# A change to a kernel

A Trainium2 kernel in raw Bass. Each change is traced through the code before it is run; then its result is given, and at the end why.

## The inputs

From the reference program:

~~~python
D_MODEL = 1024
BATCH = 1
SEQ = 256
DEPTH = 1
GDN_HEAD_K = 128
GDN_HEAD_V = 128
GDN_HEADS = D_MODEL // GDN_HEAD_V
GDN_CONV = 4
GDN_CHUNK = 64
GDN_QK_DIM = GDN_HEADS * GDN_HEAD_K
GDN_V_DIM = GDN_HEADS * GDN_HEAD_V
GDN_CONV_DIM = 2 * GDN_QK_DIM + GDN_V_DIM
ATT_HEAD_DIM = 128
ATT_HEADS = D_MODEL // ATT_HEAD_DIM
ATT_KV_HEADS = 2
ATT_Q_DIM = ATT_HEADS * ATT_HEAD_DIM
ATT_KV_DIM = ATT_KV_HEADS * ATT_HEAD_DIM
IDX_HEADS = 8
IDX_DIM = 64
TOPK_MAX = 256
Q_BLOCK = 128
ROPE_THETA = 500000.0
ROPE_FRACTION = 4
D_FF = 4 * D_MODEL
EPS = 1e-6
IN_SPLITS = (GDN_CONV_DIM, GDN_V_DIM, GDN_HEADS, GDN_HEADS,
             ATT_Q_DIM, ATT_KV_DIM, ATT_KV_DIM,
             IDX_HEADS * IDX_DIM, IDX_DIM, IDX_HEADS,
             D_MODEL, D_MODEL)
IN_PROJ_DIM = (GDN_CONV_DIM + GDN_V_DIM + 2 * GDN_HEADS + ATT_Q_DIM + 2 * ATT_KV_DIM
               + IDX_HEADS * IDX_DIM + IDX_DIM + IDX_HEADS + 2 * D_MODEL)
CHUNK = 64
HEAD_DIM = 64
N_RET_HEADS = 8
def setup_inputs(seed=0):
    out = dict(first_inputs(seed))
    for name, value in second_inputs(seed + 1).items():
        if name != "x":
            out[name + "_2"] = value
    return out
def setup_inputs(seed=0):
    import zlib
    import numpy as np
    out = dict(_drawn_inputs(seed))
    spreads = {}
    factors = {'gdn_norm_g': 7.23,
     'q_norm_g': 8.0,
     'k_norm_g': 8.0,
     'norm_mlp_g': 2.917,
     'g_mix_2': 4.637,
     'g_ret_out_2': 8.0,
     'g_fox_q_2': 8.0,
     'g_fox_k_2': 8.0,
     'g_xattn_2': 8.0,
     'g_mem_2': 8.0,
     'g_xq_2': 8.0,
     'g_xk_2': 8.0,
     'g_ffn_2': 15.438}
    for name, (base, spread) in spreads.items():
        noise = np.random.default_rng([zlib.crc32(name.encode()), seed]).standard_normal(out[name].shape)
        drawn = base * np.exp(spread * noise) if base else spread * noise
        out[name] = __import__('jax').numpy.asarray(drawn.astype(out[name].dtype))
    for name, factor in factors.items():
        out[name] = (out[name] * factor).astype(out[name].dtype)
    return out
~~~

## The kernel

This version passes the check below. Parts that the changes do not touch are left out, as marked.

~~~python
from contextlib import ExitStack
import concourse.bass as bass
from concourse import mybir
F32 = mybir.dt.float32
F32R = mybir.dt.float32r
ALU = mybir.AluOpType
ACT = mybir.ActivationFunctionType
AX_X = mybir.AxisListType.X
P = 128
SEQ = 256
NT = SEQ // P
D = 1024
KT = D // P
EPS = 1e-6
NCOL = 512
CK = 4
SLOTS = 4
DFF = 4096
# ... lines 19 to 29 left out
C_ID, C_ONES, C_CUM, C_ZERO, C_TRI, C_TRIX, C_NEG, C_LEV = 0, 128, 256, 384, 512, 640, 768, 896
# ... lines 31 to 68 left out
def retention_weights():
    import numpy as np
    w = np.zeros((P, 8 * 384), np.float32)
    s, t = np.arange(SEQ)[:, None], np.arange(SEQ)[None, :]
# ... lines 73 to 79 left out
def build(nc, x_in, norm_mix_g, w_in, conv_w, a_log, dt_bias, gdn_norm_g, q_norm_g, k_norm_g, w_out,
# ... lines 81 to 84 left out
    with ctx:
        def sb(name, shape, dt=F32, stack=None):
            return (stack or ctx).enter_context(nc.sbuf_tensor(name, shape, dt))
        named = {}
        def sem(name):
            if name not in named:
                named[name] = ctx.enter_context(nc.semaphore(name))
            return named[name]
        blocks = []
        def segment(name, w, first, widths, kt=KT):
            start = len(blocks)
            for width in widths:
                chunk0 = blocks[-1]["chunk0"] + blocks[-1]["chunks"] if blocks else 0
                blocks.append(dict(seg=name, w=w, col=first, n=width, kt=kt, chunk0=chunk0, chunks=-(-kt // CK)))
                first += width
# ... lines 100 to 106 left out
        B_O = segment("out", w_out[0], 0, [512] * 2)
        B_UP = segment("up", w_mlp_up[0], 0, [512] * 8)
        B_DN = segment("down", w_mlp_down[0], 0, [512] * 2, kt=DFF // P)
# ... lines 110 to 113 left out
        B_XO = segment("xo", w_xo_2[0], 0, [512] * 2)
        B_GU = len(blocks)
        for c in range(0, DFF2, 512):
            n = min(512, DFF2 - c)
            segment("gate2", w_gate_2[0], c, [n])
            segment("up2", w_up_2[0], c, [n])
        B_D2 = segment("down2", w_down_2[0], 0, [512] * 2, kt=DFF2 // P)
        B_END = len(blocks)
        EARLY = [B_O + 1, B_DN + 1, B_O2 + 1, B_XO + 1, B_D2 + 1]
        V_QG, V_KG, V_GN, V_DT, V_AL, V_BF, V_FQ, V_FK, V_XQ, V_XK, V_RO = 0, 128, 256, 384, 392, 400, 408, 472, 536, 792, 1048
        V_N = V_RO + NCOL
        with nc.sbuf_tensor("raw", [P, SLOTS, CK, NCOL], F32) as raw:
# ... lines 126 to 133 stand in the diff
        cw = sb("cw", [P, 4, 24])
        vec = sb("vec", [P, V_N])
        sm = sb("sm", [P, 640])
        ident = cst[:, C_ID:C_ID + P]
# ... lines 138 to 143 stand in the diff
        def root(name):
            return ROOTS.index(name) + 1
        MIXER = 24800
        a1 = ExitStack()
        ar = sb("mix1", [P, MIXER], F32, a1)
        a1.close()
# ... lines 150 to 156 stand in the diff
        a3.close()
        a4 = ExitStack()
        h2_hi = sb("h2_hi", [P, DFF2 // P, SEQ], F32R, a4)
        h2_lo = sb("h2_lo", [P, DFF2 // P, SEQ], F32R, a4)
        hid2 = sb("hid2", [P, NT, NCOL], F32, a4)
        sg2 = sb("sg2", [P, 2, NT, NCOL], F32, a4)
        a4.close()
        def view(base, at, *shape):
            n = 1
            for s in shape:
                n *= s
            v = base[:, at:at + n]
# ... lines 169 to 179 left out
        ZG = view(ar, 10416, NT, D)
        OA = view(ar, 12464, NT, 8, 128)
        TMP = view(ar, 14512, 2, NCOL)
        YT = view(ar, 15536, 24, SEQ)
# ... lines 184 to 186 left out
        qT = view(ar, 15536, 8, SEQ)
        kT = view(ar, 17584, 2, SEQ)
        iqT = view(ar, 18096, 4, SEQ)
        ikT = view(ar, 19120, SEQ)
        IKD = view(ar, 19376, NT, 2, 64)
        SC = view(ar, 19632, NT, SEQ)
        BIAS = view(ar, 20144, NT, SEQ)
        RT = view(ar, 20656, 4, NT * 160)
        RTI = view(ar, 21936, 4, NT * 72)
        RL = view(ar, 22512, 8, SEQ)
# ... lines 197 to 218 left out
        def st(at, n):
            return sm[:, at:at + n]
        SS, RS = st(0, 12), st(12, 12)
        HRS, QRS = st(24, 2), st(26, 2)
        SSA, RNA = st(28, 20), st(48, 20)
        IWS = st(68, 16)
        MX8 = st(84, 16)
        NEGM, SUMS, RSUM = st(100, 32), st(132, 32), st(164, 32)
        GA_, BT = st(196, 16), st(212, 16)
        SP = st(228, 48)
        GC = st(276, 32)
        EG, ED = st(340, 16), st(356, 16)
        KDF, BRK = st(372, 8), st(404, 16)
        RNE, VRK = st(308, 16), st(324, 16)
        SSK, RQK = st(420, 32), st(452, 32)
        SSO, RSO = st(484, 16), st(500, 16)
        FSQ, FQ = SP[:, 0:16], SP[:, 16:32]
        MHALF = st(540, 64)
        FL = st(608, 16).rearrange("p (t h) -> p t h", t=2)
        SSF, RNF = SSK, RQK
# ... lines 239 to 245 stand in the diff
        MG2 = view(ar2, 10256, NT, D)
        MEM = view(ar2, 12304, NT, D)
        T0 = 14352
        RT2 = view(ar2, T0, 4, NT * 512)
        rqT = view(ar2, T0, 4, SEQ)
        rkT = view(ar2, T0 + 1024, 4, SEQ)
        PT2 = view(ar2, T0 + 2048, 3072)
        RSQ = view(ar2, T0 + 1024, NT, NCOL)
        TG = view(ar2, 23632, NT, NCOL)
        SQR = view(ar2, 21584, NT, 16, 64)
        QA = view(ar2, 19472, NT, 8, 66)
        KA = view(ar2, 20528, NT, 8, 66)
        qaT = view(ar2, T0, 8, SEQ)
        kaT = view(ar2, T0 + 2048, 8, SEQ)
# ... lines 260 to 265 left out
        xqT = view(ar2, T0, 8, SEQ)
        xkT = view(ar2, T0 + 2048, 8, SEQ)
# ... lines 268 to 277 left out
        def at(base, step, i):
            return base if i is None else base + step * i
        def chunk_shape(b, c):
            return min(CK, blocks[b]["kt"] - CK * c), blocks[b]["n"]
        BY_POOL = {(b, 1) for b in (B_Q + 4, B_Q + 5)} | {(b, c) for b in range(B_GB + 1, B_Z + 2) for c in range(2)} | {(B_D2, 1)}
        assert all(c < blocks[b]["chunks"] for b, c in BY_POOL)
        def block_columns(b):
            first = blocks[b]["col"] - (A0 if blocks[b]["seg"] == "a" else 2048)
            return slice(first, first + blocks[b]["n"])
        def pool_chunk(b, c):
            return (b, c) in BY_POOL
        def low_parts(b, c):
            mine = pool_chunk(b, c)
            return sum(pool_chunk(e, d) == mine for e in range(b + 1) for d in range(blocks[e]["chunks"]) if (e, d) <= (b, c))
# ... lines 292 to 295 left out
        def half_bank(bank, lv):
            return bank[:, 0:SEQ].rearrange("p (a m h) -> p a m h", a=4, h=1 << lv)
# ... lines 298 to 300 left out
        def _(sp):
            def load(b, c, i=None):
# ... lines 303 to 305 left out
                if n >= SLOTS:
                    sp.wait_ge(sem("mm_done"), at(n - SLOTS + 1, 4, i))
# ... lines 308 to 325 left out
            for q in range(4):
                c, j = divmod(q, 2)
                cols = slice(SEQ * q, SEQ * q + SEQ)
                sp.dma_start(x[:, :, cols], x_in[0].rearrange("(t p) d -> p t d", p=P)[:, :, cols]).then_inc(sem(f"x_in{q}"), 16)
                src = blocks[0]["w"][2 * P * q:2 * P * q + 2 * P, blocks[0]["col"]:blocks[0]["col"] + NCOL]
                sp.dma_start(raw[:, c, 2 * j:2 * j + 2, :], src.rearrange("(k p) n -> p k n", p=P))\
                    .then_inc(sem(f"loaded{c}" if j else f"first{c}"), 16)
            b = 0
            while b < B_END:
                pairs = 0
                while (b >= 2 and b + 2 * pairs + 1 < B_END
                       and all(blocks[b + 2 * pairs + j]["seg"] == blocks[b]["seg"] and blocks[b + 2 * pairs + j]["n"] == NCOL
                               and blocks[b + 2 * pairs + j]["chunks"] == 2 for j in range(2))):
                    pairs += 1
                if pairs >= 2:
                    with sp.Fori(0, pairs) as i:
# ... lines 342 to 345 left out
                else:
                    for c in range(0 if b else 2, blocks[b]["chunks"]):
# ... lines 348 to 356 left out
        def _(pe):
            act_w = (s_hi, s_lo)
            def mm(b, i=None, stat=act_w, turned=None, hidden=None, quarters=None):
                blk = blocks[b]
                pairs = range(blk["kt"] // 2) if quarters is None else quarters
                if b >= 2 and pairs[0] == 0:
                    pe.wait_ge(sem("ev0"), at(b - 1, 2, i))
                    pe.wait_ge(sem("ev1"), at(b - 1, 2, i))
                for pair in pairs:
                    c = 2 * pair // CK
                    n = blk["chunk0"] + c
                    kn, width = chunk_shape(b, c)
                    if b == 0:
                        pe.wait_ge(sem("split_lo" if pair % 2 else "first_lo"), c + 1)
                    elif 2 * pair == CK * c:
                        pe.wait_ge(sem("split_lo_pool" if pool_chunk(b, c) else "split_lo"), at(low_parts(b, c), 4, i))
# ... lines 373 to 379 stand in the diff
                        o = G[b % 2][t][:, 0:width]
                        hi, lo = (s[:, kt, P * t:P * t + P] for s in stat)
                        wh, wl = (s[:, n % SLOTS, kt - CK * c, 0:width] for s in (w_hi, w_lo))
                        nc.tensor.matmul(o, hi, wh, start=kt == 0, stop=False)
                        nc.tensor.matmul(o, hi, wl, start=False, stop=False)
                        last = nc.tensor.matmul(o, lo, wh, start=False, stop=kt == blk["kt"] - 1)
                        if early and t == 0 and kt == blk["kt"] - 1:
                            last.then_inc(sem("first_tile"), 1)
                    if kt == CK * c + kn - 1:
                        last.then_inc(sem("mm_done"), 1)
            def turn(src, waits, banks=range(4)):
                for q in banks:
                    for s, v in waits(q):
                        pe.wait_ge(sem(s), v)
                    for kk in range(2):
                        for t in range(NT):
                            last = nc.tensor.transpose(M[q][:, (2 * kk + t) * P:(2 * kk + t + 1) * P], src(2 * q + kk, t), ident)
                    last.then_inc(sem("turn_pe"), 1)
            def xtile(kt, t):
                return x[:, t, P * kt:P * kt + P]
            def spin(n):
                for _ in range(n):
                    nc.tensor.matmul(G[1][0][:, :], idle[:, 0:P], idle[:, P:P + NCOL], start=True, stop=True)
# ... lines 403 to 405 left out
            nc.tensor.transpose(M[0][:, 0:8], hidden_rows[0:8, :], ident[0:8, 0:8]).then_inc(sem("vec_pe"), 1)
            turn(xtile, lambda q: [(f"x_in{q}", 16), ("vec_dve", 1)], banks=range(2))
            spin(2)
            mm(B_A, turned=4, quarters=[0])
            turn(xtile, lambda q: [(f"x_in{q}", 16)], banks=range(2, 4))
            mm(B_A, turned=4, quarters=[1, 2, 3])
            for k in range(1, 5):
                mm(B_A + k)
                if k == 3:
                    pe.wait_ge(sem("rows_in"), 16 * 6)
                    nc.tensor.transpose(M[0][:, 0:48], hidden_rows[0:48, :], ident[0:48, 0:48])
                    nc.tensor.transpose(M[0][:, 128:224], conv_rows[0:96, :], ident[0:96, 0:96]).then_inc(sem("vec_pe"), 1)
            mm(B_Q)
            def operands(banks):
                for e in banks:
                    if e >= 3:
                        pe.wait_ge(sem("relu"), 6)
# ... lines 423 to 425 left out
                    for j in range(1 if e == 2 else 2):
                        for t in range(NT):
# ... lines 428 to 432 left out
                            last = nc.tensor.transpose(o[:, (2 * j + t) * P:(2 * j + t + 1) * P], src, ident)
# ... lines 434 to 438 left out
            for t in range(NT):
                for par in (0, 1) if t == 0 else (1, 0):
                    for q in range(4):
                        bank = par if t == 0 else 2 * par + q // 2
                        if t == 1 and par == 0 and q % 2 == 0:
                            pe.wait_ge(sem("relu"), 2)
# ... lines 445 to 458 left out
            def attention(work, queries, keys, values, width, exps, exps_turned):
# ... lines 460 to 473 left out
                def turned(k):
# ... lines 475 to 503 left out
            pe.wait_ge(sem("relu"), 6)
# ... lines 505 to 510 left out
            pe.wait_ge(sem("ev0"), B_Q + 6)
            pe.wait_ge(sem("ev1"), B_Q + 6)
# ... lines 513 to 579 left out
            for k, lv in enumerate(LEVELS):
# ... lines 581 to 592 left out
                if lv != LEVELS[-1]:
                    if k == 0:
                        pe.wait_ge(sem("base_even"), 8 * NB)
                    for u in range(4):
                        pe.wait_ge(sem("inv_xt"), 4 * k + u + 1)
                        for q in range(4):
                            last = nc.tensor.transpose(M[u][:, P * q:P * q + P], XT[:, 4 * u + q, :], ident)
# ... lines 600 to 612 left out
            mm(B_GA + 1, quarters=[1])
# ... lines 614 to 637 left out
                    last = nc.tensor.matmul(M[half][:, P * q:P * q + P], YT[:, h, P:2 * P], ST[:, h, :], start=True, stop=True)
                last.then_inc(sem("o_pe"), 1)
            for half in range(2):
                pe.wait_ge(sem("st_v"), half + 1)
                for q in range(4):
                    h = 4 * half + q
                    last = nc.tensor.matmul(M[2 + half][:, P * q:P * q + P], QK[:, 8 + h, :], UV[:, 1, h, :], start=True, stop=True)
                last.then_inc(sem("o_pe"), 1)
            mm(B_GA + 1, quarters=[2, 3])
            for half in range(2):
                turn(lambda kt, t: O1[:, t, kt, :], lambda q: [("o_done", 1 + q // 2)], banks=range(2 * half, 2 * half + 2))
# ... lines 649 to 681 stand in the diff
            for e in range(4):
                for j in range(2):
                    for t in range(NT):
                        c = (RQ if e < 2 else RK) + P * (2 * (e % 2) + j)
                        last = nc.tensor.transpose(M[e][:, (2 * j + t) * P:(2 * j + t + 1) * P], P2R[:, t, c:c + P], ident)
                last.then_inc(sem("retT"), 1)
            mm(B_2 + 4)
            mm(B_2 + 5)
            pe.wait_ge(sem("ret_act"), 2)
            pe.wait_ge(sem("ret_dve"), 2)
# ... lines 692 to 720 left out
            turn(lambda kt, t: MEM[:, t, P * kt:P * kt + P], lambda q: [("ret_oc", q - 1)] if q >= 2 else [])
            mm(B_KV, turned=20)
            mm(B_KV + 1, quarters=[0])
# ... lines 724 to 727 left out
            mm(B_KV + 1, quarters=[1, 2, 3])
# ... lines 729 to 751 left out
            turn(xtile, lambda q: [("ev0", B_O2 + 1 + q // 2), ("ev1", B_O2 + 1 + q // 2), ("turn_lo", 24)])
            def cross_operands(banks):
                for e in banks:
                    if e >= 4:
                        pe.wait_ge(sem("xT_act" if e % 2 == 0 else "xT_dve"), (e - 4) // 2 + 1)
                        pe.wait_ge(sem("ev0"), B_XQ + 1 + (e - 4) // 2)
                        pe.wait_ge(sem("ev1"), B_XQ + 1 + (e - 4) // 2)
# ... lines 759 to 783 left out
            turn(xtile, lambda q: [("ev0", B_XO + 1 + q // 2), ("ev1", B_XO + 1 + q // 2), ("turn_lo", 32)])
            def hidden2(p, i=None, q_n=2):
                pe.wait_ge(sem("hid2_sq"), at(p + 1, 1, i))
                for q in range(q_n):
                    if p >= 1 or i is not None:
                        pe.wait_ge(sem("hid2_lo"), at(2 * (p - 1) + q + 1, 2, i))
# ... lines 790 to 811 left out
        def _(act):
# ... lines 813 to 818 left out
            def split(b, c, i=None):
                n = blocks[b]["chunk0"] + c
                kn, width = chunk_shape(b, c)
                act.wait_ge(sem(f"loaded{n % SLOTS}"), at(16 * (n // SLOTS + 1), 16, i))
                nc.scalar.activation(w_hi[:, n % SLOTS, 0:kn, 0:width], raw[:, n % SLOTS, 0:kn, 0:width], ACT.Copy)\
                    .then_inc(sem("split_hi"), 1)
            def begin(b, i=None):
                for c in range(2, blocks[b]["chunks"]):
                    split(b, c, i)
                if b + 1 < B_END:
                    for c in range(2):
                        split(b + 1, c, i)
            def mm_finished(b, i=None):
                act.wait_ge(sem("mm_done"), at(blocks[b]["chunk0"] + blocks[b]["chunks"], 4, i))
            def project(b, dst, scale, i=None):
                mm_finished(b, i)
                nc.scalar.activation(dst, G[b % 2][0][:, 0:blocks[b]["n"]], ACT.Copy, scale=scale).then_inc(sem("ev0"), 1)
# ... lines 836 to 851 left out
            act.dma_start(ident, consts[:, C_ID:C_ID + P]).then_inc(sem("ident_in"), 16)
            act.dma_start(hidden_rows[0:8, :], norm_mix_g[0].rearrange("(k p) -> k p", p=P)).then_inc(sem("ident_in"), 16)
            for q in range(4):
                c, j = divmod(q, 2)
                act.wait_ge(sem(f"loaded{c}" if j else f"first{c}"), 16)
# ... lines 857 to 872 left out
            act.wait_ge(sem("ev1"), 5)
            act.wait_ge(sem("ev0"), 5)
# ... lines 875 to 897 left out
            nc.scalar.activation(RL[:, 0:8:2, 0:P], M[0].rearrange("p (a b) -> p a b", a=4), ACT.Relu).then_inc(sem("relu"), 1)
            act.wait_ge(sem("scores"), 2)
            nc.scalar.activation(RL[:, 1:8:2, 0:P], M[1].rearrange("p (a b) -> p a b", a=4), ACT.Relu).then_inc(sem("relu"), 1)
            begin(B_Q + 2)
            act.wait_ge(sem("acc"), 1)
            for n, (bank, h0) in enumerate(((2, 1), (3, 5), (0, 0), (1, 4))):
                act.wait_ge(sem("scores"), 3 + n)
                nc.scalar.activation(RL[:, h0:h0 + 3:2, :], M[bank].rearrange("p (a b) -> p a b", a=2), ACT.Relu).then_inc(sem("relu"), 1)
# ... lines 906 to 941 left out
            def taken_back(e):
# ... lines 943 to 945 left out
                bank = M[3]
# ... lines 947 to 955 left out
            for e in range(13):
# ... lines 957 to 964 left out
                if e >= 1:
                    act.wait_ge(sem("conv_dve"), e)
                    bank = M[(e - 1) % 3].rearrange("p (a b) -> p a b", a=2)
                    nc.scalar.activation(bank, YT[:, 2 * e - 2:2 * e, :], ACT.Tanh, scale=0.5).then_inc(sem("conv_tanh"), 1)
                if e in (4, 8):
                    b = B_GB + (e == 8)
                    for t in range(NT):
                        gate(b, G[b % 2][t][:, :], t, HRS[:, t:t + 1]).then_inc(sem("gb_tanh"), 1)
# ... lines 973 to 987 left out
            for u in range(4):
                act.wait_ge(sem("gdn_kq"), u + 1)
                for q in range(4):
                    n = 4 * u + q
                    ins = nc.scalar.activation(QK[:, n, :], M[(u + 2) % 4][:, P * q:P * q + P], ACT.Copy, scale=RQK[:, 16 + n:17 + n])
# ... lines 993 to 999 left out
            for k, lv in enumerate(LEVELS):
                for u in range(4):
# ... lines 1002 to 1004 left out
                    nc.scalar.activation(blocks_of(PS[:, 4 * u:4 * u + 4, :], lv, 0), half_bank(M[u], lv), ACT.Copy).then_inc(sem("inv_pc"), 1)
                if lv != LEVELS[-1]:
                    for u in range(4):
# ... lines 1008 to 1011 left out
                        nc.scalar.activation(old, new, ACT.Copy).then_inc(sem("inv_x"), 1)
                        if lv == 4 and u < 2:
                            gate(B_GA, TMP[:, u], u, HRS[:, u:u + 1], []).then_inc(sem(f"ev{u}"), 1)
            for half in range(2):
# ... lines 1016 to 1018 left out
                nc.scalar.activation(WT[:, 4 * half:4 * half + 4, :], M[half].rearrange("p (a b) -> p a b", a=4), ACT.Copy, scale=-1.0).then_inc(sem("gdn_wc"), 1)
            for half in range(2):
                act.wait_ge(sem("st_kv"), half + 1)
                nc.scalar.activation(ST[:, 4 * half:4 * half + 4, :], M[2 + half].rearrange("p (a b) -> p a b", a=4), ACT.Copy).then_inc(sem("st_new"), 1)
            def output_squares(t):
                for h in range(8):
                    ins = nc.scalar.activation(junk[:, P * h:P * h + P], O1[:, t, h, :], ACT.Square, accum_out=SSO[:, 8 * t + h:8 * t + h + 1])
                ins.then_inc(sem("o_sq"), 1)
            for half in range(2):
                act.wait_ge(sem("o_pe"), half + 1)
                sig(nc.scalar.activation(O1[:, 0, 4 * half:4 * half + 4, :], M[half].rearrange("p (a b) -> p a b", a=4), ACT.Copy), "o_copied")
            own("o_copied")
            act.wait_ge(sem("back_act"), 8)
            output_squares(0)
            act.wait_ge(sem("o_sq"), 1)
            act.wait_ge(sem("o_raw"), 2)
            output_squares(1)
            for t in range(NT):
                gate(B_GA + 1, TMP[:, t], t, HRS[:, t:t + 1], [("gate_used", 1)]).then_inc(sem(f"ev{t}"), 1)
            act.wait_ge(sem("o_sq"), 2)
            turn_hi()
            begin(B_O)
            begin(B_O + 1)
            turn_hi(NORMS["mlp"])
# ... lines 1043 to 1068 stand in the diff
            turn_hi(NORMS["mix2"])
            act.wait_ge(sem("ev0"), B_2)
            act.wait_ge(sem("ev1"), B_2)
            act.dma_start(WR, ret_w).then_inc(sem("ret_w_in"), 16)
            act.dma_start(MEM, mem_2[0].rearrange("(t p) d -> p t d", p=P)).then_inc(sem("mem_in"), 16)
            squares(2, x)
            act.wait_ge(sem("root"), root("mix2"))
            rs2 = RS[:, 4:5]
            for k in range(4):
                begin(B_2 + k)
                project(B_2 + k, P2R[:, 0, NCOL * k:NCOL * k + NCOL], rs2)
            begin(B_2 + 4)
            for e, dst in ((0, rqT[:, 0:2, :]), (2, rkT[:, 0:2, :])):
                act.wait_ge(sem("retT"), e + 1)
                nc.scalar.activation(dst, M[e].rearrange("p (a b) -> p a b", a=2), ACT.Copy).then_inc(sem("ret_act"), 1)
# ... lines 1084 to 1087 left out
            act.wait_ge(sem("ev0"), B_2 + 6)
            act.wait_ge(sem("ev1"), B_2 + 6)
            for t in range(NT):
                ins = nc.scalar.activation(SQR[:, t], P2F[:, t, 0:1024].rearrange("p (h d) -> p h d", d=64), ACT.Square)
# ... lines 1092 to 1095 left out
            for t in range(NT):
                act.wait_ge(sem("ret_o"), t + 1)
                nc.scalar.activation(MG2[:, t, 0:NCOL], M[2 + t][:, :], ACT.Copy).then_inc(sem("ret_oc"), 1)
# ... lines 1099 to 1102 left out
            act.wait_ge(sem("ev0"), B_2 + 4)
            act.wait_ge(sem("ev1"), B_2 + 4)
            nc.scalar.activation(TG, P2R[:, :, RG:RG + NCOL], ACT.Tanh, scale=0.5).then_inc(sem("rg_tanh"), 1)
            act.wait_ge(sem("ret_cen"), 1)
            nc.scalar.activation(RSQ, MG2[:, :, 0:NCOL], ACT.Square).then_inc(sem("ret_sq"), 1)
# ... lines 1108 to 1112 left out
            rs4 = RS[:, 6:7]
# ... lines 1114 to 1116 left out
            for e in range(0, 8, 2):
                act.wait_ge(sem("foxT_pe"), e + 1)
                dst = (qaT if e < 4 else kaT)[0:66, 2 * (e % 4):2 * (e % 4) + 2, :]
                nc.scalar.activation(dst, M[e % 4][0:66, :].rearrange("p (a b) -> p a b", a=2), ACT.Copy).then_inc(sem("foxT_act"), 1)
# ... lines 1121 to 1131 left out
            act.wait_ge(sem("ev0"), B_O2)
            act.wait_ge(sem("ev1"), B_O2)
            nc.scalar.activation(SQX, KV[:, :, 0:D], ACT.Square).then_inc(sem("x_sqk"), 1)
            begin(B_O2 + 1)
            turn_hi(NORMS["xattn"])
            act.wait_ge(sem("ev0"), B_XQ)
            act.wait_ge(sem("ev1"), B_XQ)
            squares(4, x)
            act.wait_ge(sem("root"), root("xattn"))
            for k in range(2):
                begin(B_XQ + k)
                project(B_XQ + k, XQ[:, 0, NCOL * k:NCOL * k + NCOL], RS[:, 8:9])
                act.wait_ge(sem("ev0"), B_XQ + k + 1)
                act.wait_ge(sem("ev1"), B_XQ + k + 1)
# ... lines 1146 to 1154 left out
                for e in (4 * k, 4 * k + 2):
                    act.wait_ge(sem("xT_pe"), e + 1)
                    dst = (xkT if e < 4 else xqT)[:, 2 * (e % 4):2 * (e % 4) + 2, :]
                    nc.scalar.activation(dst, M[e % 4].rearrange("p (a b) -> p a b", a=2), ACT.Copy).then_inc(sem("xT_act"), 1)
# ... lines 1159 to 1165 left out
            act.wait_ge(sem("ev0"), B_GU)
            act.wait_ge(sem("ev1"), B_GU)
            squares(5, x)
            act.wait_ge(sem("root"), root("ffn"))
            def gate_tanh(p, i=None):
# ... lines 1171 to 1173 left out
                for t in range(NT):
                    if i is not None or p > 0:
                        act.wait_ge(sem(f"ev{t}"), at(b - 1, 2, i))
                    nc.scalar.activation(sg2[:, 0, t, 0:n], G[b % 2][t][:, 0:n], ACT.Tanh, scale=RS5H[:, t:t + 1]).then_inc(sem("gate_tanh"), 1)
            def scale_hidden(p, i=None):
                n = blocks[B_GU + 2 * p]["n"]
                for t in range(NT):
                    act.wait_ge(sem(f"ev{t}"), at(B_GU + 2 * p + 2, 2, i))
                    ins = nc.scalar.activation(hid2[:, t, 0:n], hid2[:, t, 0:n], ACT.Copy, scale=RS5Q[:, t:t + 1])
                ins.then_inc(sem("hid2_sq"), 1)
            def hidden2_hi(p, i=None, q_n=2):
                for q in range(q_n):
                    act.wait_ge(sem("hid2_pe"), at(2 * p + q + 1, 2, i))
# ... lines 1187 to 1213 left out
        def _(dve):
# ... lines 1215 to 1219 left out
            def link(ins):
                sig(ins, "dve_step")
                dve.wait_ge(sem("dve_step"), seen["dve_step"])
            def split(b, c, i=None):
# ... lines 1224 to 1227 left out
                dve.wait_ge(sem("split_hi"), at(n + 1, 4, i))
                s = n % SLOTS
                V.tensor_tensor(w_lo[:, s, 0:kn, 0:width], raw[:, s, 0:kn, 0:width], w_hi[:, s, 0:kn, 0:width].bitcast(F32), ALU.subtract)\
                    .then_inc(sem("split_lo"), 1)
            def begin(b, i=None):
                for c in range(2, blocks[b]["chunks"]):
                    split(b, c, i)
                if b + 1 < B_END:
                    for c in range(2):
                        split(b + 1, c, i)
            def mm_finished(b, i=None):
                dve.wait_ge(sem("mm_done"), at(blocks[b]["chunk0"] + blocks[b]["chunks"], 4, i))
            def project(b, dst, scale, i=None):
                mm_finished(b, i)
                V.tensor_scalar(dst, G[b % 2][1][:, 0:blocks[b]["n"]], scale, None, ALU.mult).then_inc(sem("ev1"), 1)
            def residual(b, half, last=False):
                for t in range(NT):
                    if b in EARLY and t == 0:
                        dve.wait_ge(sem("first_tile"), EARLY.index(b) + 1)
                    else:
                        mm_finished(b)
                    cols = x[:, t, NCOL * half:NCOL * half + NCOL]
                    ins = V.tensor_tensor(cols, G[b % 2][t][:, :], cols, ALU.add)
                    ins.then_inc(sem("x_final") if last else sem(f"ev{t}"), 1)
            def turn_lo(norm=None, banks=range(4)):
                for q in banks:
                    dve.wait_ge(sem("turn_hi"), seen.get("turn_lo", 0) + 1)
# ... lines 1255 to 1257 left out
                    else:
                        for kk in range(2):
                            kt = 2 * q + kk
# ... lines 1261 to 1263 left out
            def mean_squares(norm):
                dve.wait_ge(sem("stat_ss"), 2 * norm + 2)
                V.tensor_scalar(RS[:, 2 * norm:2 * norm + 2], SS[:, 2 * norm:2 * norm + 2], 1 / D, EPS, ALU.mult, ALU.add).then_inc(sem("root_asked"), 1)
# ... lines 1267 to 1276 left out
            for q in range(4):
# ... lines 1278 to 1281 left out
                V.tensor_tensor(w_lo[:, c, k, :], raw[:, c, k, :], w_hi[:, c, k, :].bitcast(F32), ALU.subtract)\
                    .then_inc(sem("split_lo" if j else "first_lo"), 1)
# ... lines 1284 to 1298 left out
            dve.wait_ge(sem("ev0"), 5)
            dve.wait_ge(sem("ev1"), 5)
# ... lines 1301 to 1309 left out
            V.tensor_scalar(SSA, SSA, 1 / P, EPS, ALU.mult, ALU.add).then_inc(sem("root_asked"), 1)
# ... lines 1311 to 1326 left out
            for t in range(NT):
                ns = P * (t + 1)
                dve.wait_ge(sem("relu"), 2 if t == 0 else 6)
# ... lines 1330 to 1371 left out
            def attention(work, scale, width, mask, lm, pts, dst):
# ... lines 1373 to 1391 left out
                def turned(k):
# ... lines 1393 to 1425 left out
            def z_block(b, half):
                for t in range(NT):
                    dve.wait_ge(sem("z_tanh"), 2 * half + t + 1)
                    cols = ZG[:, t, NCOL * half:NCOL * half + NCOL]
                    V.scalar_tensor_tensor(cols, cols, 1.0, G[b % 2][t][:, :], ALU.add, ALU.mult).then_inc(sem(f"ev{t}"), 1)
# ... lines 1431 to 1441 left out
            for e in range(16):
# ... lines 1443 to 1458 left out
                if e in (5, 9):
                    b = B_GB + (e == 9)
                    cols = slice(NCOL * (e == 9), NCOL * (e == 9) + NCOL)
                    for t in range(NT):
                        dve.wait_ge(sem("gb_tanh"), 2 * (b - B_GB) + t + 1)
                        V.scalar_tensor_tensor(oa[:, t, cols], G[b % 2][t][:, :], 1.0, oa[:, t, cols], ALU.add, ALU.mult).then_inc(sem(f"ev{t}"), 1)
                if e == 12:
                    z_block(B_Z, 0)
                    dve.wait_ge(sem("back_act"), 8)
                    V.tensor_scalar(SSK, SSK, 0.25, EPS, ALU.mult, ALU.add).then_inc(sem("root_asked"), 1)
# ... lines 1469 to 1479 left out
            def decayed(dst, u, factors, name):
                bank = M[(u + 2) % 4]
# ... lines 1482 to 1508 left out
            def gate_a(b, half):
                cols = slice(NCOL * half, NCOL * half + NCOL)
                for t in range(NT):
                    dve.wait_ge(sem(f"ev{t}"), b + 1)
                    ins = V.scalar_tensor_tensor(ZG[:, t, cols], TMP[:, t], 1.0, ZG[:, t, cols], ALU.add, ALU.mult)
                sig(ins, "gate_used")
            for k, lv in enumerate(LEVELS):
# ... lines 1516 to 1521 left out
                if k == 0:
                    for t in range(NT):
                        dve.wait_ge(sem(f"ev{t}"), B_Z + 2)
# ... lines 1525 to 1537 left out
            def output_norm(t):
# ... lines 1539 to 1541 left out
                V.tensor_scalar(SSO[:, c], SSO[:, c], EPS, None, ALU.add).then_inc(sem("root_asked"), 1)
# ... lines 1543 to 1556 left out
            for half in range(2):
                hh = slice(4 * half, 4 * half + 4)
                dve.wait_ge(sem("o_pe"), 5 + half)
                sig(V.tensor_tensor(O1[:, 1, hh, :], M[2 + half].rearrange("p (a b) -> p a b", a=4), O1[:, 1, hh, :], ALU.add), "o_raw")
# ... lines 1561 to 1566 left out
            cols, o = halves[0]
            sig(V.scalar_tensor_tensor(o, oa[:, :, cols], 0.5, o, ALU.mult, ALU.add), "o_done")
            cols, o = halves[1]
            for t in range(NT):
                dve.wait_ge(sem(f"ev{t}"), B_GA + 2)
                link(V.scalar_tensor_tensor(o[:, t], TMP[:, t], 1.0, o[:, t], ALU.add, ALU.mult))
                ins = V.scalar_tensor_tensor(o[:, t], oa[:, t, cols], 0.5, o[:, t], ALU.mult, ALU.add)
                if t == 0:
                    turn_lo(banks=range(2))
            sig(ins, "o_done")
            turn_lo(banks=range(2, 4))
            begin(B_O)
            residual(B_O, 0)
            begin(B_O + 1)
            residual(B_O + 1, 1)
# ... lines 1582 to 1619 stand in the diff
            rs2 = RS[:, 5:6]
            for k in range(4):
                begin(B_2 + k)
                project(B_2 + k, P2R[:, 1, NCOL * k:NCOL * k + NCOL], rs2)
                if k == 1:
                    dve.wait_ge(sem("ev0"), B_2 + 2)
                    dve.wait_ge(sem("ev1"), B_2 + 2)
                    qk = P2R[:, :, 0:1024].rearrange("p t (h d) -> p t h d", d=64)
                    cr, sr = (spread(cst[:, C_ROPE_R + 64 * n:C_ROPE_R + 64 * n + 64].rearrange("p (t d) -> p t d", t=2), 2, 16) for n in range(2))
                    pr = [RT2[:, n].rearrange("p (t h d) -> p t h d", t=2, h=16) for n in range(4)]
                    sig(rotate(qk[:, :, :, 0:32], qk[:, :, :, 32:64], cr, sr, pr, V, link), "ret_rot")
# ... lines 1631 to 1647 left out
            link(V.tensor_reduce(SSF, SQR.rearrange("p t h d -> p (t h) d"), AX_X, ALU.add))
            V.tensor_scalar(SSF, SSF, 1 / 64, EPS, ALU.mult, ALU.add).then_inc(sem("root_asked"), 1)
# ... lines 1650 to 1653 left out
            for t in range(NT):
                dve.wait_ge(sem("ret_oc"), t + 1)
                ins = V.tensor_reduce(MU[:, 8 * t:8 * t + 8], ret[t], AX_X, ALU.add)
            link(ins)
            turn_lo(NORMS["mem"])
# ... lines 1659 to 1661 left out
            for t in range(NT):
                ins = V.tensor_tensor(ret[t], ret[t], spread(MU[:, 8 * t:8 * t + 8], 2, 64), ALU.subtract)
            ins.then_inc(sem("ret_cen"), 1)
            dve.wait_ge(sem("ev0"), B_2 + 8)
            dve.wait_ge(sem("ev1"), B_2 + 8)
            link(V.tensor_tensor(sp2, P2F[:, :, 1536:1544], spread(vec[:, V_BF:V_BF + 8], 1, 2), ALU.add))
# ... lines 1668 to 1670 left out
            link(V.tensor_reduce(VAR, RSQ.rearrange("p t (h d) -> p (t h) d", d=64), AX_X, ALU.add))
            V.tensor_scalar(VAR, VAR, 1 / 64, EPS, ALU.mult, ALU.add).then_inc(sem("root_asked"), 1)
            dve.wait_ge(sem("f_ln"), 1)
            V.tensor_tensor(FL.rearrange("p t h -> p (t h)"), FL.rearrange("p t h -> p (t h)"), SP[:, 16:32], ALU.subtract).then_inc(sem("fox_f"), 1)
# ... lines 1675 to 1729 left out
            V.tensor_scalar(SSX, SSX, 1 / 256, EPS, ALU.mult, ALU.add).then_inc(sem("root_asked"), 1)
# ... lines 1731 to 1745 left out
            for k in range(2):
                begin(B_XQ + k)
                project(B_XQ + k, XQ[:, 1, NCOL * k:NCOL * k + NCOL], RS[:, 9:10])
                for e in (4 * k + 1, 4 * k + 3):
# ... lines 1750 to 1752 left out
                    if e == 5:
                        dve.wait_ge(sem("x_sqq"), 2)
                        V.tensor_scalar(SSX, SSX, 1 / 256, EPS, ALU.mult, ALU.add).then_inc(sem("root_asked"), 1)
# ... lines 1756 to 1770 left out
            V.tensor_tensor(RS5Q, RS5H, RS[:, 10:12], ALU.mult).then_inc(sem("rs5"), 1)
            def gate_mul(p, i=None):
                b = B_GU + 2 * p
                n = blocks[b]["n"]
                for t in range(NT):
                    dve.wait_ge(sem("gate_tanh"), at(2 * p + t + 1, 2, i))
                    V.scalar_tensor_tensor(sg2[:, 1, t, 0:n], sg2[:, 0, t, 0:n], 1.0, G[b % 2][t][:, 0:n], ALU.add, ALU.mult).then_inc(sem(f"ev{t}"), 1)
            def up_mul(p, i=None):
# ... lines 1779 to 1781 left out
                for t in range(NT):
                    dve.wait_ge(sem(f"ev{t}"), at(b, 2, i))
                    if i is not None or p > 0:
                        dve.wait_ge(sem("hid2_pe"), at(2 * p, 2, i))
                    V.tensor_tensor(hid2[:, t, 0:n], sg2[:, 1, t, 0:n], G[b % 2][t][:, 0:n], ALU.mult).then_inc(sem(f"ev{t}"), 1)
            def hidden2_lo(p, i=None, q_n=2):
                for q in range(q_n):
                    dve.wait_ge(sem("hid2_hi"), at(2 * p + q + 1, 2, i))
                    kk = bass.ds(at(4 * p + 2 * q, 4, i), 2)
# ... lines 1791 to 1818 left out
        def _(pool):
# ... lines 1820 to 1834 left out
            pool.wait_ge(sem("mm_done"), 3)
# ... lines 1836 to 1845 left out
            pool.wait_ge(sem("ev0"), 5)
            pool.wait_ge(sem("ev1"), 5)
# ... lines 1848 to 1935 left out
~~~

## The check

Each version is built for the chip and then run in the instruction-level simulator with its race detector on. The run must end, and the outputs must be finite and agree with the reference within bounds. A version can fail by a data race, a semaphore race, a deadlock, NaN or inf, wrong values, a read of memory that it has not written, or a refusal by the build. The simulator fills memory that was never written with NaN and refuses most reads of bytes that still belong to an earlier tile. The race detector takes semaphore waits and drains, with what follows from them, as order. Queue order serves between TensorE's matmuls and transposes, except in the row-tile case below; on another engine it does not order a compute instruction's write after an earlier compute instruction's read, whatever the distance. It also counts as data races, when nothing orders them, two engines on one PSUM bank and 32-partition quadrant, reads included; two matmuls from different row tiles of one tiling mode into one bank and quadrant; and two Pool instructions in which different Q7 cores both read or both write the same 16 partitions, the cores being counted from each operand's start partition. A wait on an engine's compute instruction covers its earlier compute instructions. Most reads of SBUF or PSUM bytes last written under another tensor's name are refused, padding included.

## Change 1, to the kernel above

~~~diff
--- before.py
+++ after.py
@@ -126,8 +126,8 @@
             pass
         w_lo = sb("w_lo", [P, SLOTS, CK, NCOL], F32R)
         w_hi = sb("w_hi", [P, SLOTS, CK, NCOL], F32R)
-        s_hi = sb("s_hi", [P, KT, SEQ], F32R)
-        s_lo = sb("s_lo", [P, KT, SEQ], F32R)
+        s_both = sb("s_both", [P, KT, 2, SEQ], F32R)
+        s_hi, s_lo = s_both[:, :, 0, :], s_both[:, :, 1, :]
         x = sb("x", [P, NT, D])
         cst = sb("cst", [P, C_N])
         gains = sb("gains", [P, 6, KT])
@@ -138,6 +138,7 @@
         junk = sb("junk", [P, D], mybir.dt.bfloat16)
         G = [[ctx.enter_context(nc.psum_tensor(f"gemm{s}{t}", [P, NCOL], F32)) for t in range(NT)] for s in range(2)]
         M = [ctx.enter_context(nc.psum_tensor(f"mixbank{i}", [P, NCOL], F32)) for i in range(4)]
+        UP_BANKS = [[G[0][0], G[0][1], G[1][0], G[1][1]], M]
         NORMS = dict(mix=0, mlp=1, mix2=2, xattn=3, mem=4, ffn=5)
         NORM_NAMES = ("mix", "mlp", "mix2", "mem", "xattn", "ffn")
         ROOTS = ("mix", "att", "gdn", "o0", "o1", "mlp", "mix2", "fox", "mem", "ret", "xk", "xattn", "xq", "ffn")
@@ -150,7 +151,7 @@
         a2 = ExitStack()
         hT_hi = sb("hT_hi", [P, DFF // P, SEQ], F32R, a2)
         hT_lo = sb("hT_lo", [P, DFF // P, SEQ], F32R, a2)
-        hid = sb("hid", [P, 2, NT, NCOL], F32, a2)
+        hid = sb("hid", [P, 8, SEQ], F32, a2)
         a2.close()
         a3 = ExitStack()
         ar2 = sb("mix2", [P, MIXER], F32, a3)
@@ -239,7 +240,7 @@
         SSX, RNX = st(28, 8), st(48, 16)
         XSC = st(68, 8)
         MU, VAR, RSTD = GA_, BT, EG
-        RS5H, RS5Q = st(624, 2), st(626, 2)
+        RS5H, RS5Q, RS1Q = st(624, 2), st(626, 2), st(628, 2)
         P2R = view(ar2, 0, NT, 2048)
         P2F = view(ar2, 4096, NT, W2 - 2048)
         WR = view(ar2, 7184, 3072)
@@ -373,7 +374,7 @@
                     if turned is not None:
                         pe.wait_ge(sem("turn_lo"), turned - KT // 2 + pair + 1)
                     if hidden is not None:
-                        pe.wait_ge(sem(hidden), pair + 1)
+                        pe.wait_ge(sem(hidden), (2 if hidden == "hid_lo" else 1) * (pair + 1))
                     early = b in EARLY and 2 * pair == blk["kt"] - 2
                     tiles = [(kt, t) for kt in (2 * pair, 2 * pair + 1) for t in range(NT)]
                     for kt, t in sorted(tiles, key=lambda tile: tile[1]) if early else tiles:
@@ -649,33 +650,46 @@
                 mm(B_O, turned=8, quarters=range(1) if half == 0 else range(1, 4))
             mm(B_O + 1)
             turn(xtile, lambda q: [("ev0", B_O + 1 + q // 2), ("ev1", B_O + 1 + q // 2), ("turn_lo", 8)])
-            def hidden(b, i=None):
-                pe.wait_ge(sem("hid_sq"), at(b + 1, 2, i))
-                for q in range(2):
-                    bank = M[2 * (b % 2) + q]
-                    if b >= 2 or i is not None:
-                        pe.wait_ge(sem("hid_lo"), at(2 * (b - 2) + q + 1, 4, i))
-                    for kk in range(2):
-                        for t in range(NT):
-                            c = P * (2 * q + kk)
-                            last = nc.tensor.transpose(bank[:, (2 * kk + t) * P:(2 * kk + t + 1) * P], hid[:, b % 2, t, c:c + P], ident)
-                    last.then_inc(sem("hid_pe"), 1)
-            mm(B_UP, turned=12)
-            mm(B_UP + 1)
-            hidden(0)
-            mm(B_UP + 2)
-            hidden(1)
-            with pe.Fori(0, 2) as i:
+            def up(b, i=None):
+                first = b == 0 and i is None
+                if b < 2 and i is None:
+                    pe.wait_ge(sem("ev0"), B_UP)
+                    pe.wait_ge(sem("ev1"), B_UP)
+                else:
+                    pe.wait_ge(sem("ev0"), at(B_UP + b - 1, 2, i))
+                    pe.wait_ge(sem("ev1"), at(B_UP + b - 1, 2, i))
+                if b == 1 and i is None:
+                    pe.wait_ge(sem("turn_lo"), 12)
+                def tile_products(kt, f):
+                    n = blocks[B_UP + b]["chunk0"] + kt // CK
+                    o = UP_BANKS[b % 2][f]
+                    wh, wl = (w[:, n % SLOTS, kt % CK, P * f:P * f + P] for w in (w_hi, w_lo))
+                    nc.tensor.matmul(o[:, :], wh, s_both[:, kt].rearrange("p a b -> p (a b)"), start=kt == 0, stop=False)
+                    return nc.tensor.matmul(o[:, 0:SEQ], wl, s_hi[:, kt, :], start=False, stop=kt == KT - 1)
+                pe.wait_ge(sem("split_lo"), at(low_parts(B_UP + b, 0), 4, i))
+                for kt in range(CK):
+                    if first and kt % 2 == 0:
+                        pe.wait_ge(sem("turn_lo"), 12 - KT // 2 + kt // 2 + 1)
+                    for f in range(4):
+                        last = tile_products(kt, f)
+                last.then_inc(sem("mm_done"), 1)
+                pe.wait_ge(sem("split_lo"), at(low_parts(B_UP + b, 1), 4, i))
+                if first:
+                    pe.wait_ge(sem("turn_lo"), 12)
+                for f in range(4):
+                    for kt in range(CK, KT):
+                        last = tile_products(kt, f)
+                    if f < 3:
+                        last.then_inc(sem("up_pe"), 1)
+                last.then_inc(sem("mm_done"), 1)
+            up(0)
+            up(1)
+            with pe.Fori(0, 3) as i:
                 for j in range(2):
-                    mm(B_UP + 3 + j, i)
-                    hidden(2 + j, i)
-            mm(B_UP + 7)
-            hidden(6)
-            mm(B_DN, stat=(hT_hi, hT_lo), hidden="hid_lo", quarters=[0, 1])
-            hidden(7)
-            mm(B_DN, stat=(hT_hi, hT_lo), hidden="hid_lo", quarters=range(2, DFF // P // 2))
+                    up(2 + j, i)
+            mm(B_DN, stat=(hT_hi, hT_lo), hidden="hid_lo")
             mm(B_DN + 1, stat=(hT_hi, hT_lo))
-            turn(xtile, lambda q: [("ev0", B_DN + 1 + q // 2), ("ev1", B_DN + 1 + q // 2), ("hid_lo", 16)])
+            turn(xtile, lambda q: [("ev0", B_DN + 1 + q // 2), ("ev1", B_DN + 1 + q // 2), ("hid_lo", 32)])
             for j in range(4):
                 mm(B_2 + j, turned=None if j else 16)
             pe.wait_ge(sem("ret_rot"), 1)
@@ -1043,26 +1057,18 @@
             act.wait_ge(sem("ev0"), B_UP)
             act.wait_ge(sem("ev1"), B_UP)
             squares(1, x)
-            def square_hidden(b, i=None):
-                for t in range(NT):
-                    act.wait_ge(sem(f"ev{t}"), at(B_UP + b + 1, 2, i))
-                    ins = nc.scalar.activation(hid[:, b % 2, t], hid[:, b % 2, t], ACT.Square)
-                ins.then_inc(sem("hid_sq"), 1)
             def hidden_hi(b, i=None):
-                for q in range(2):
-                    act.wait_ge(sem("hid_pe"), at(2 * b + q + 1, 4, i))
-                    nc.scalar.activation(hT_hi[:, bass.ds(at(4 * b + 2 * q, 8, i), 2), :], M[2 * (b % 2) + q].rearrange("p (a b) -> p a b", a=2), ACT.Copy)\
+                for f in range(4):
+                    act.wait_ge(sem("hid_sq"), at(4 * b + f + 1, 8, i))
+                    nc.scalar.activation(hT_hi[:, bass.ds(at(4 * b + f, 8, i), 1), :], hid[:, 4 * (b % 2) + f:4 * (b % 2) + f + 1, :], ACT.Copy)\
                         .then_inc(sem("hid_hi"), 1)
             begin(B_UP)
-            square_hidden(0)
+            hidden_hi(0)
             with act.Fori(0, 3) as i:
                 for j in range(2):
                     begin(B_UP + 1 + j, i)
-                    hidden_hi(j, i)
-                    square_hidden(1 + j, i)
+                    hidden_hi(1 + j, i)
             begin(B_UP + 7)
-            hidden_hi(6)
-            square_hidden(7)
             hidden_hi(7)
             begin(B_DN)
             begin(B_DN + 1)
@@ -1582,38 +1588,51 @@
             turn_lo(NORMS["mlp"])
             mean_squares(1)
             dve.wait_ge(sem("root"), root("mlp"))
-            def relu(b, i=None):
-                mm_finished(B_UP + b, i)
-                for t in range(NT):
-                    if i is not None or b >= 2:
-                        dve.wait_ge(sem("hid_pe"), at(2 * (b - 2) + 2, 4, i))
-                    V.tensor_scalar(hid[:, b % 2, t], G[(B_UP + b) % 2][t][:, :], RS[:, 2 + t:3 + t], 0.0, ALU.mult, ALU.max).then_inc(sem(f"ev{t}"), 1)
-            def hidden_lo(b, i=None):
-                for q in range(2):
-                    dve.wait_ge(sem("hid_hi"), at(2 * b + q + 1, 4, i))
-                    kk = bass.ds(at(4 * b + 2 * q, 8, i), 2)
-                    V.tensor_tensor(hT_lo[:, kk, :], M[2 * (b % 2) + q].rearrange("p (a b) -> p a b", a=2), hT_hi[:, kk, :].bitcast(F32), ALU.subtract)\
-                        .then_inc(sem("hid_lo"), 1)
+            def hidden_low(b, f, i=None):
+                dve.wait_ge(sem("hid_hi"), at(4 * b + f + 1, 8, i))
+                kt = bass.ds(at(4 * b + f, 8, i), 1)
+                n = 4 * (b % 2) + f
+                V.tensor_tensor(hT_lo[:, kt, :], hid[:, n:n + 1, :], hT_hi[:, kt, :].bitcast(F32), ALU.subtract).then_inc(sem("hid_lo"), 1)
+            def relu_squares(b, i=None):
+                for f in range(4):
+                    if f < 3:
+                        dve.wait_ge(sem("up_pe"), at(3 * b + f + 1, 6, i))
+                    else:
+                        mm_finished(B_UP + b, i)
+                    o, h = UP_BANKS[b % 2][f], hid[:, 4 * (b % 2) + f, :]
+                    ins = V.tensor_copy(h, o[:, SEQ:2 * SEQ])
+                    link(ins)
+                    ins = V.tensor_tensor(h, o[:, 0:SEQ], h, ALU.add)
+                    if f % 2 == 0:
+                        link(ins)
+                    else:
+                        ins.then_inc(sem(f"ev{f // 2}"), 1)
+                        dve.wait_ge(sem(f"ev{f // 2}"), at(B_UP + b + 1, 2, i))
+                    V.scalar_tensor_tensor(h, h, 0.0, h, ALU.max, ALU.mult).then_inc(sem("hid_sq"), 1)
+                    if f >= 1:
+                        hidden_low(b, f - 1, i)
             begin(B_UP)
-            relu(0)
-            begin(B_UP + 1)
-            relu(1)
-            hidden_lo(0)
-            begin(B_UP + 2)
-            relu(2)
-            hidden_lo(1)
-            with dve.Fori(0, 2) as i:
+            relu_squares(0)
+            hidden_low(0, 3)
+            with dve.Fori(0, 3) as i:
                 for j in range(2):
-                    begin(B_UP + 3 + j, i)
-                    relu(3 + j, i)
-                    hidden_lo(2 + j, i)
+                    begin(B_UP + 1 + j, i)
+                    relu_squares(1 + j, i)
+                    hidden_low(1 + j, 3, i)
             begin(B_UP + 7)
-            relu(7)
-            hidden_lo(6)
-            hidden_lo(7)
+            relu_squares(7)
+            hidden_low(7, 3)
+            V.tensor_tensor(RS1Q, RS[:, 2:4], RS[:, 2:4], ALU.mult).then_inc(sem("rs1"), 1)
+            dve.wait_ge(sem("rs1"), 1)
             for j in range(2):
                 begin(B_DN + j)
-                residual(B_DN + j, j)
+                for t in range(NT):
+                    if j == 1 and t == 0:
+                        dve.wait_ge(sem("first_tile"), EARLY.index(B_DN + 1) + 1)
+                    else:
+                        mm_finished(B_DN + j)
+                    cols = x[:, t, NCOL * j:NCOL * j + NCOL]
+                    V.scalar_tensor_tensor(cols, G[(B_DN + j) % 2][t][:, :], RS1Q[:, t:t + 1], cols, ALU.mult, ALU.add).then_inc(sem(f"ev{t}"), 1)
             turn_lo(NORMS["mix2"])
             mean_squares(2)
             dve.wait_ge(sem("root"), root("mix2"))
~~~

### Trace

1. Hunks in order.
- `s_both` [P, KT, 2, SEQ] replaces `s_hi` and `s_lo`, which become slices of it.
- `UP_BANKS` maps even up blocks to the four G banks and odd ones to M.
- `hid` becomes [P, 8, SEQ].
- `RS1Q` is placed at sm columns 628 and 629.
- `mm` counts `hid_lo` by two per pair.
- PE `up(b)` replaces `mm`/`hidden` for eight blocks, with the new semaphore `up_pe`, and `hid_pe` disappears.
- ScalarE `hidden_hi` reads `hid` instead of PSUM, and `square_hidden` goes.
- VectorE gets `relu_squares`, `hidden_low`, `rs1` and a scaled residual for B_DN.

2. Sizes. `s_both` holds 8*2*256 = 4096 words, as two tensors of 2048 did. `hid` holds 8*256 = 2048 words, as 2*2*512 did. `RS1Q` ends at 630, below 640. Its printed neighbours are RS5H (624, 625), RS5Q (626, 627), FL (608 to 623) and MHALF (540 to 603), so nothing printed overlaps. The sm names in the left-out lines cannot be checked.

3. Is the arithmetic kept? The stationary operand is `w_hi[..., P*f:P*f+P]`, 128 by 128, and the moving operand is `s_both[:, kt]`, 512 columns, which exactly fills one 2 KiB bank. Columns 0:256 get wh·s_hi plus wl·s_hi, and columns 256:512 get wh·s_lo. Their sum is the three-product result with features on partitions. `max(h,0)*h` is the squared relu. The token factor rs is left out and returns as rs² in the B_DN residual: the output of B_DN has tokens on partitions and RS1Q[:, t] is per token. The scaling agrees.

4. Accumulation flags. For one bank, the kt = 0 matmul over 512 columns has start set, which clears the bank and writes every column. The wl matmul then adds on 0:256. Interleaving f uses other banks, so no group clears another's bits. The product on 256:512 never carries stop, but the last wl matmul into the same bank does; for the chip, the Trainium skill's PSUM page says last_mm behaves as flag 0. This closes.

5. PE against bank readers. up(0) waits for ev0 and ev1 to reach B_UP, which covers the B_O and B_O+1 residuals, so all four G banks are free. up(1) uses M and waits `turn_lo` 12, the last VectorE reads of the transposes; `turn_lo` itself waits on `turn_hi`. up(2) waits for ev at B_UP+1, where ev0 comes from f=1 and ev1 from f=3 of block 0. The ev1 instruction is the last VectorE read of those banks, so it covers the earlier ones. Last trip, up(7): ev at B_UP+6, meaning block 5, is the last M user. mm(B_DN) waits B_DN-1 = B_UP+7, which is block 6 evacuated from G. The later `turn` into M waits at least B_DN+1, past block 7. These hold.

6. PE counts. `up_pe` gets three per block; VectorE waits 3b+f+1 with step 6 per trip of two blocks. For b=1, f=0, i=0 that is 4, and for i=2 it is 16, which is block 5's first. `mm_done` gets two per block, with slot numbers repeating every four chunks, so a fixed slot in the loop is right. `hid_lo` gets four per block, 32 in total; pair 15 waits 32. These agree.

7. Deadlock question. VectorE in `relu_squares(0)` at f=1 waits hid_hi 1. ScalarE has issued `begin(B_UP)` and sits in `hidden_hi(0)` waiting hid_sq 1, which VectorE has already incremented. up(2) needs the split of B_UP+2, made by `begin(B_UP+1)` on both engines after block 0, and that needs only mm_done of block 0. No cycle appears.

8. ScalarE indices. Block 1+j at i: hid_sq 4b+f+1+8i, hid slot 4*(b%2)+f, row 4b+f+8i. For j=0, i=2 (block 5): rows 20 to 23, slots 4 to 7. VectorE uses the same numbers.

9. Are VectorE's own dependencies on h ordered? Each f does `V.tensor_copy(h, o[:, SEQ:2*SEQ])`, `link(ins)`, then `tensor_tensor(h, o[:, 0:SEQ], h)`, then for even f `link(ins)`, for odd f an `ev` wait, then the square. The link is `sig(ins, "dve_step")` followed by `dve.wait_ge(sem("dve_step"), seen["dve_step"])`. It takes no `i`, and `seen` is a Python count.

10. Links per block: f=0 two, f=1 one, f=2 two, f=3 one, so six. Block 0 is traced outside the loop; let the count then be S. The body of `dve.Fori(0, 3)` is traced once for two blocks, and its links bake in waits S+1 to S+12. In trip 0 the semaphore goes from S to S+12 and every wait is real.

11. Trip 1 starts with the semaphore at S+12. The copy for block 3, f=0 will raise it to S+13, but the wait behind it is still for S+1 and passes at once. The add then reads h (hid slot 4) with nothing ordering it after the copy's write. Its only other waits came before the copy: `up_pe` at 3*1+0+1+6 = 10. The square that follows at f=0 reads h after an equally stale wait for S+2. The Trainium skill's VectorE page says the DRAIN does not make a same-engine read-after-write safe, and the add also rewrites the copied bytes.

12. Could another line close it? The odd-f wait `at(B_UP + b + 1, 2, i)` does scale with i, but covers only add to square. The copy-to-add pair depends on link for every f. The definitions of `sig` and `seen` are in left-out lines; the printed `link` reads a plain value with no loop term, and printed loop helpers such as `gate_mul` and `up_mul` use named semaphores with `at`. After the loop the semaphore stands at S+36 while `seen` is S+12, so `relu_squares(7)` and later links are stale as well.

13. Remaining places. RS1Q is written, `rs1` is waited for, then read: ordered. Reuse of an hid slot after ScalarE's read is covered by the `hid_hi` wait in `hidden_low`. Residual waits for j=0 use `mm_finished(B_DN)` and for j=1, t=0 use `first_tile`, as `early` provides.

14. Weighing. Values, banks, counts and progress hold on the printed lines. The constant link wait inside the hardware loop leaves copy and add on `hid` unordered from the second trip, on every schedule. A semaphore complaint is conceivable but the unordered access to h is the direct effect. The forecast is a data race on `hid` in trip 1 of the VectorE loop.

Verdict before the run: it fails with a data race (chance of passing: 6 in 100).

### Result

The version failed with a data race.

~~~text
RaceCondition: Single-core race (core 0)
READ(hid) without proper synchronization with prior op WRITE(hid) which is DVE instruction #476, but this READ is only synchronized with DVE instructions through #471.
Prior Instruction I-6877 : DVE TensorCopy wait:S[up_pe]>=R[DVE_tmp_6874] out=[dt.float32@hid_set+1024:[[2048, 128], [1, 256]]] in=[dt.float32@mixbank0_set+256:[[512, 128], [1, 256]]]  update:S[dve_step]++1
Current Instruction I-6879 : DVE TensorTensor wait:S[dve_step]>=137 out=[dt.float32@hid_set+1024:[[2048, 128], [1, 256]]] in=[dt.float32@mixbank0_set:[[512, 128], [1, 256]], dt.float32@hid_set+1024:[[2048, 128], [1, 256]]] op=AluOpType.add  update:S[dve_step]++1
~~~

## Trying a fix

Step 11 found it: the copy into hid at +1024 (slot 4, reading mixbank0) is DVE #476, and the add waits only for dve_step 137, step 10's S+1, covering instructions through #471. Every copy, and even-f add, needs a wait that advances with i.

~~~diff
--- before.py
+++ after.py
@@ -1601,9 +1601,11 @@
                         mm_finished(B_UP + b, i)
                     o, h = UP_BANKS[b % 2][f], hid[:, 4 * (b % 2) + f, :]
-                    ins = V.tensor_copy(h, o[:, SEQ:2 * SEQ])
-                    link(ins)
+                    step = 6 * b + (3 * f + 1) // 2 + 1
+                    V.tensor_copy(h, o[:, SEQ:2 * SEQ]).then_inc(sem("up_step"), 1)
+                    dve.wait_ge(sem("up_step"), at(step, 12, i))
                     ins = V.tensor_tensor(h, o[:, 0:SEQ], h, ALU.add)
                     if f % 2 == 0:
-                        link(ins)
+                        ins.then_inc(sem("up_step"), 1)
+                        dve.wait_ge(sem("up_step"), at(step + 1, 12, i))
                     else:
                         ins.then_inc(sem(f"ev{f // 2}"), 1)
~~~

`up_step` rises six times per block: copies are numbers 1, 3, 4 and 6, even-f adds 2 and 5. Step 12 matches two blocks per trip; block 7 starts after 42. No link stays in the loop, so later `dve_step` waits are exact again. The waits also order reuse of hid after `hidden_low`. One more semaphore and a possible clash of `RS1Q` with a left-out sm name are the remaining risks, both modest. Chance of passing: 84 in 100.

The patched version passed the check.

The run confirms that waits advancing with `i` close the race on `hid`, and that no second fault was hidden behind it; the patched version was not run on a chip. The patch cures the fault with no more order than `link` was meant to give, and keeps the change whole. "Every copy" is too wide: block 0 is traced outside the loop, so its `link` waits were real. "Covering instructions through #471" does not describe the wait for `dve_step` 137, which the copy of trip 0 had already met. By the printed order, #471 is block 2's last square, five instructions before the copy, and VectorE knew of it through the `hid_hi` wait in `hidden_low`. That 137 is S+1, and that the later `dve_step` waits are exact again, rests on the left-out lines for `sig` and `seen`. No other printed line calls `link` inside a `Fori`.

## Why change 1 failed

A VectorE read of what VectorE has just written needs, on every trip of a hardware loop, a wait or drain between the two that cannot pass before that trip's write has finished. The rule comes from the message and the code.

Before the change, `relu` wrote `hid` from PSUM in one instruction, and VectorE did not read it back. Its other dependencies in the loop went through named semaphores with `at`.

A chip would be exposed too: the Trainium skill's VectorE page says that the DRAIN does not make a same-engine read-after-write safe, with stale tails measured. This kernel on a chip is not run.

The trace in hindsight. The forecast was right, by the true cause. Steps 9 to 11 decided it, and they hold. Step 12 rested on left-out lines for `sig` and `seen`; the constant wait in the message agrees with its reading. Its second point, that `seen` lags after the loop, concerns later links. The patched version has no such lag from these lines, because the copies and adds no longer raise `dve_step`. Step 13 covers reuse of a `hid` slot after ScalarE's read, but not after VectorE's own read in `hidden_low`; the next block's waits on later VectorE instructions order that reuse in the patched version.

To carry over. When a helper that waits on a Python-side running count is called inside a hardware loop such as `Fori`, check its wait on the second trip: the increments accumulate but the constant does not, so same-engine VectorE dependencies lose their order.
